# A change to a kernel

A Trainium2 kernel in raw Bass. Each change is traced through the code before it is run; then its result is given, and at the end why.

## The inputs

From the reference program:

~~~python
D_MODEL = 1024
BATCH = 1
SEQ = 512
DEPTH = 2
GRID_W = 64
CTX_LEN = 256
N_Q_HEADS = 8
N_KV_HEADS = 2
GROUP = N_Q_HEADS // N_KV_HEADS
HEAD_DIM = 64
ATTN_WIDTH = N_Q_HEADS * HEAD_DIM
KV_WIDTH = N_KV_HEADS * HEAD_DIM
CONV_WIDTH = D_MODEL - ATTN_WIDTH
IN_WIDTH = ATTN_WIDTH + 2 * KV_WIDTH + 2 * CONV_WIDTH
CONV_KERNEL = 31
CONV_PAD = CONV_KERNEL // 2
WINDOW = 128
BLOCK_Q = 128
SPAN = BLOCK_Q + 2 * WINDOW
D_FF = -(-8 * D_MODEL // (3 * 256)) * 256
ROPE_BASE = 10000.0
ROPE_HALF = HEAD_DIM // 2
ROPE_FREQS = HEAD_DIM // 4
EPS = 1e-6
NEG_INF = -1e30
SCALE = HEAD_DIM ** -0.5
kernel_name = "hybrid_swa_conformer_dit"
_drawn_inputs = setup_inputs
def setup_inputs(seed: int = 0) -> dict:
    key = jax.random.key(seed)
    ks = jax.random.split(key, 20)
    f32 = jnp.float32
    nrm = lambda k, shape, s: jax.random.normal(k, shape, f32) * s
    return {
        "x": nrm(ks[0], (BATCH, SEQ, D_MODEL), 1.0),
        "c": nrm(ks[1], (BATCH, D_MODEL), 1.0),
        "ctx": nrm(ks[2], (BATCH, CTX_LEN, D_MODEL), 1.0),
        "c_ctx": nrm(ks[3], (D_MODEL,), 1.0),
        "w_ada": nrm(ks[4], (DEPTH, D_MODEL, 6 * D_MODEL), D_MODEL ** -0.5),
        "b_ada": nrm(ks[5], (DEPTH, 6 * D_MODEL), 0.02),
        "g_mix": 1.0 + nrm(ks[6], (DEPTH, D_MODEL), 0.05),
        "w_in": nrm(ks[7], (DEPTH, D_MODEL, IN_WIDTH), D_MODEL ** -0.5),
        "attn_sink": nrm(ks[8], (DEPTH, N_Q_HEADS), 1.0),
        "w_dw": nrm(ks[9], (DEPTH, CONV_KERNEL, CONV_WIDTH), CONV_KERNEL ** -0.5),
        "b_dw": nrm(ks[10], (DEPTH, CONV_WIDTH), 0.02),
        "ln_g": 1.0 + nrm(ks[11], (DEPTH, CONV_WIDTH), 0.05),
        "ln_b": nrm(ks[12], (DEPTH, CONV_WIDTH), 0.02),
        "g_attn_out": 1.0 + nrm(ks[13], (DEPTH, ATTN_WIDTH), 0.05),
        "g_conv_out": 1.0 + nrm(ks[14], (DEPTH, CONV_WIDTH), 0.05),
        "w_out": nrm(ks[15], (DEPTH, D_MODEL, D_MODEL), D_MODEL ** -0.5),
        "g_ffn": 1.0 + nrm(ks[16], (DEPTH, D_MODEL), 0.05),
        "w_gate_up": nrm(ks[17], (DEPTH, D_MODEL, 2 * D_FF), D_MODEL ** -0.5),
        "w_down": nrm(ks[18], (DEPTH, D_FF, D_MODEL), D_FF ** -0.5),
        "g_final": 1.0 + nrm(ks[19], (D_MODEL,), 0.05),
    }
def setup_inputs(seed=0):
    import zlib
    import numpy as np
    out = dict(_drawn_inputs(seed))
    spreads = {}
    factors = {'attn_sink': 8.0, 'b_dw': 3.931, 'ln_b': 5.275}
    for name, (base, spread) in spreads.items():
        noise = np.random.default_rng([zlib.crc32(name.encode()), seed]).standard_normal(out[name].shape)
        drawn = base * np.exp(spread * noise) if base else spread * noise
        out[name] = __import__('jax').numpy.asarray(drawn.astype(out[name].dtype))
    for name, factor in factors.items():
        out[name] = (out[name] * factor).astype(out[name].dtype)
    return out
~~~

## The kernel

This version passes the check below. Parts that the changes do not touch are left out, as marked.

~~~python
import math
from contextlib import ExitStack
import numpy as np
import concourse.bass as bass
from concourse import mybir
F32, F32R, BF16 = mybir.dt.float32, mybir.dt.float32r, mybir.dt.bfloat16
ALU, ACT, AX = mybir.AluOpType, mybir.ActivationFunctionType, mybir.AxisListType
P = 128
D = 1024
DT = D // P
DEPTH = 2
N, L = 512, 256
T = N + L
TB, NB, LB = T // P, N // P, L // P
HEADS, KV, HD = 8, 2, 64
GRP = HEADS // KV
AW = HEADS * HD
CW = D - AW
# ... lines 19 to 31 left out
MODS = 6
# ... lines 33 to 48 left out
PHASES = [("u", 4, 8), ("qkv", 3, 8), ("ob", 2, 8), ("oa", 2, 8)]
for c_, k_ in enumerate(CHUNKS):
    PHASES += [(f"gu{c_}", k_, 8), (f"dn{c_}", 4, k_)]
PAIRS_OF = {name_: pairs_ for name_, pairs_, _ in PHASES}
FIRST, USES = {}, {}
# ... lines 54 to 73 left out
class Rows:
    def __init__(self, flat):
        self.flat = flat
    def __getitem__(self, key):
        _, k, cols = key
# ... lines 79 to 81 left out
        self.engine, self.sem, self.n = engine, sem, 0
# ... lines 83 to 86 left out
def hybrid_backbone(nc, x_lat, x_con, params, w_ada_first, w_ada, w_conv, w_mix, w_out, w_gu, w_dn0, w_dn1, w_dn2,
                    rope, ident_in, masks_in, out):
    with ExitStack() as ctx:
        def sb(name, shape, dt=F32):
            return ctx.enter_context(nc.sbuf_tensor(name, shape, dt))
        def sem(name):
            return ctx.enter_context(nc.semaphore(name))
# ... lines 94 to 109 left out
        ssum = sb("ssum", [P, T])
        sq = [sb(f"sq{j}", [P, T]) for j in range(2)]
# ... lines 112 to 119 left out
        mod = sb("mod", [P, DEPTH, MODS * DT, 2])
# ... lines 121 to 127 left out
        mean_col = sb("mean_col", [P, 2])
        ones = sb("ones", [P, P])
        pick = sb("pick_stream", [P, 2, 32])
        per_tok = sb("per_tok", [P, 2, TB])
# ... lines 132 to 139 left out
        eps = sb("eps", [P, 1])
        sb("gap_line_h", [P, LINE])
        with ExitStack() as h_scope:
# ... lines 143 to 153 left out
            with ExitStack() as s:
                conv_high = s.enter_context(nc.sbuf_tensor("conv_high", [P, CT, ZW], F32R))
                conv_low = s.enter_context(nc.sbuf_tensor("conv_low", [P, CT, T], F32R))
                s.enter_context(nc.sbuf_tensor("gap_k_stacked", [P, KV * 2 * T], F32))
                attn_high = s.enter_context(nc.sbuf_tensor("attn_high", [P, CT, T], F32R))
                attn_low = s.enter_context(nc.sbuf_tensor("attn_low", [P, CT, T], F32R))
            with ExitStack() as s:
                s.enter_context(nc.sbuf_tensor("gap_z_conv", [P, CT * (ZW + T)], F32))
                s.enter_context(nc.sbuf_tensor("gap_k", [P, KV * 2 * T + HEADS * T - 2 * SH * RW], F32))
# ... lines 163 to 165 left out
            with ExitStack() as s:
                s.enter_context(nc.sbuf_tensor("gap_conv", [P, CT * (ZW + T)], F32))
                ada_in_u = s.enter_context(nc.sbuf_tensor("ada_in_u", [P, AGW], F32))
            with ExitStack() as s:
                s.enter_context(nc.sbuf_tensor("gap_z_conv_0", [P, CT * ZW + T], F32))
                ada_in_cv = s.enter_context(nc.sbuf_tensor("ada_in_conv", [P, AGW], F32))
            with ExitStack() as s:
                s.enter_context(nc.sbuf_tensor("gap_ff", [P, 2 * max(CHUNKS) * T + 16], F32))
                ada_in_ff = s.enter_context(nc.sbuf_tensor("ada_in_ff", [P, AGW], F32))
            with ExitStack() as s:
                s.enter_context(nc.sbuf_tensor("gap_line", [P, 8], F32))
# ... lines 177 to 183 left out
            with ExitStack() as s:
                s.enter_context(nc.sbuf_tensor("gap_ff_last", [P, 2 * max(CHUNKS) * N], F32))
                xg = s.enter_context(nc.sbuf_tensor("x_final_gain", [P, DT, N], F32))
            ffH, ffL = (aH, lastH), (aL, lastL)
        with ExitStack() as s:
            prob = s.enter_context(nc.sbuf_tensor("prob", [P, 3, 5 * P + 8], F32))
            V = s.enter_context(nc.sbuf_tensor("v_tokens", [P, TB, KV * HD], F32))
            s.enter_context(nc.sbuf_tensor("gap", [P, CT * HW - (5 * P + 8) * 3 - TB * KV * HD], F32))
            aT = s.enter_context(nc.sbuf_tensor("attn_out", [P, CT, T], F32))
            s.enter_context(nc.sbuf_tensor("gap2", [P, CT * (HW - T)], F32))
            PT = s.enter_context(nc.sbuf_tensor("probT", [P, 2, 5, GRP, P], F32))
        bank = ctx.enter_context(nc.psum_tensor("banks", [P, 8, 512], F32))
        wide = bank[:].rearrange("p b n -> p (b n)")
        ADA, SMALL, BC, PTB = 4, 5, 6, 4
# ... lines 198 to 229 left out
        gemm = sem("gemm_tile_done")
        slot_free = [sem(f"slot_read_out{j}") for j in range(2)]
# ... lines 232 to 235 left out
        sum_ok, tok_mm, tok_root = sem("feature_sum_ready"), sem("token_sums_turned"), sem("token_root_done")
        tok_add = sem("token_sum_added")
        diag_ok, bc_ok = sem("diagonal_ready"), sem("stat_broadcast_done")
        sq_ok, sq_used = sem("square_ready"), sem("square_added")
# ... lines 240 to 258 left out
        xg_ok, xg_last, inv_ok = sem("x_gain_ready"), sem("x_gain_last_ready"), sem("token_inverse_ready")
# ... lines 260 to 262 left out
        def col(name, i, layer=0):
            o = (layer * LAYER_COLS if name not in ("g_final", "cond") else 0) + OFF[name] + i
            return par[:, o:o + 1]
# ... lines 266 to 285 left out
        STATS = [(l, s) for l in range(DEPTH) for s in ("n1", "n1c", "mean", "var", "cn", "an", "n2")
# ... lines 287 to 290 left out
        root_index = {s: i for i, s in enumerate([s for s in STATS if s[1] != "mean"])}
# ... lines 292 to 297 left out
        sq_index, n = {}, 0
        for l in range(DEPTH):
            for s, tiles in [("x", DT), ("xc", DT)] * (l == 0) + [("cn", CT), ("an", CT), ("oa", DT), ("dn2", DT)]:
                sq_index[l, s] = n
                n += tiles
        def first_block(key):
            return NB if key[1] == "n1c" else 0
        def last_n1(layer):
            return layer, "n1" if layer else "n1c"
        def token_rows(key, blocks):
            first = BC if key[1] == "var" else SMALL if key in ((0, "n1"), (0, "n1c")) else ADA
            return wide[:, 512 * first:512 * first + P * blocks]
        def turned_roots(key, blocks):
            first = SMALL if key in ((0, "n1"), (0, "n1c")) else BC
            return wide[:, 512 * first:512 * first + P * blocks]
# ... lines 313 to 318 stand in the diff
        def units_before(unit):
            return DT * (unit[0] - 3) + unit[1]
        def gates_before(layer, where):
            return layer * (CT + FT) + (CT if where == "gu" else 0)
        def ada_units(layer, name, block):
            if (layer, name) not in ADA_IN:
                return []
            blocks = 2 * PAIRS_OF[name]
# ... lines 327 to 354 left out
        def _(sp):
# ... lines 356 to 397 left out
            for layer in range(DEPTH):
                for name, pairs, ktiles in PHASES:
# ... lines 400 to 419 left out
                    else:
# ... lines 421 to 425 left out
                            for u in late:
                                load_ada(u)
                        with sp.Fori(int(ahead), pairs) as i:
                            for j in range(2):
# ... lines 430 to 436 stand in the diff
            sp.wait_ge(y_out, 16 * 2 * NB)
        @block.tensor
        def _(pe):
            mm = nc.tensor.matmul
            def ada_unit(unit):
# ... lines 442 to 444 left out
                for q in range(4):
                    last = mm(bank[32 * q:32 * q + 32, ADA, :], cond[:, k, :], tile[:, 512 * q:512 * q + 512],
# ... lines 447 to 482 left out
            def stat_tokens(key, blocks):
# ... lines 484 to 487 left out
                last.then_inc(tok_mm, 1)
            def stat_broadcast(key, blocks):
# ... lines 490 to 493 left out
                else:
                    pe.wait_ge(diag_ok, root_index[key] + 1)
# ... lines 496 to 509 left out
            def tile_product(w, k0_w, slot, ktiles, rhsH, rhsL, k0_rhs, cols, ready=None, after=()):
                for k in range(ktiles):
                    if ready is not None:
                        pe.wait_ge(ready[0], ready[1] + k + 1)
                    for n, (weights, rhs) in enumerate(((wH, rhsH), (wH, rhsL), (wL, rhsH))):
                        for bk, a, b, *to in cols:
                            to = to[0] if to else 0
                            last = mm(bank[:, 2 * slot + bk, to:to + b - a], weights[w][:, k0_w + k, :],
                                      rhs[:, k0_rhs + k, a:b], start=(k == 0 and n == 0),
                                      stop=(k == ktiles - 1 and n == 2))
                    if k == ktiles - 1:
                        last.then_inc(gemm, 1)
                    for at, issue in after:
                        if at == k:
                            issue()
            def gemm_block(layer, name, i, j, ktiles, rhsH, rhsL, cols, ready=None, after=()):
                pe.wait_ge(w_low, i * 2 + (2 * FIRST[layer, name] + j + 1))
                if not isinstance(i, int) or USES[layer, name] + i > 0:
                    pe.wait_ge(slot_free[j], i + USES[layer, name])
                tile_product(j, 0, j, ktiles, rhsH, rhsL, 0, cols, ready, after)
# ... lines 530 to 545 left out
            def last_gu(c):
# ... lines 547 to 549 left out
                for i in range(plain):
                    for j in range(2):
                        after = [(7, lambda: stat_tokens(key, NB))] if i + j == 0 else \
# ... lines 553 to 569 left out
            def context_part(t, k):
# ... lines 571 to 573 left out
                if k == DT - 1:
                    last.then_inc(gemm, 1)
            def phase(layer, name, ktiles, rhsH, rhsL, cols, ready=None, key=None, blocks=TB, first=0):
                pairs = PAIRS_OF[name]
                with_ada = (layer, name) in ADA_IN and name in ON_PE
                after = {0: [], 1: []}
                if (layer, name) in SUM_IN:
                    g = SUM_IN[layer, name]
                    after[1].append((1, lambda: ada_sum(g)))
                    after[1].append((DT - 2, lambda: ada_turn(g)))
                if name == "u" and key is not None:
                    after[1] += [(0, lambda: stat_tokens(key, blocks)), (3, lambda: stat_broadcast(key, blocks))]
                elif key is not None:
                    after[0].append((5 if blocks == TB else 7, lambda: stat_tokens(key, blocks)))
                    after[1].append((0 if blocks == TB else 2, lambda: stat_broadcast(key, blocks)))
# ... lines 589 to 594 stand in the diff
                                   after[j] if i == 0 else ())
                        if with_ada:
                            for u in ada_units(layer, name, 2 * i + j):
                                ada_unit(u)
# ... lines 599 to 607 stand in the diff
                    i, j, m = t // 4, t // 2 % 2, t % 2
                    if m == 0:
                        pe.wait_ge(w_low, 2 * (FIRST[layer, name] + i) + j + 1)
                    if t >= 2 or name == "oa":
                        pe.wait_ge(slot_free[m], USES[layer, name] + t // 2)
                    if name == "ob" and t == 0:
                        pe.wait_ge(conv_lo, CT * (layer + 1))
                    tile_product(j, 4 * m, m, CT, high, low, 0, tok_cols(blocks == TB),
# ... lines 616 to 626 left out
            def attention(layer, blocks):
# ... lines 628 to 630 left out
                def scores(n):
# ... lines 632 to 642 left out
                    elif n in (0, 3):
                        pe.wait_ge(slot_free[n % 2], USES[layer, "ob"])
# ... lines 645 to 702 left out
                after = [(at[0], lambda: scores(0)), (at[1], lambda: scores(1)), (at[2], turn_v)]
                if layer == 0:
                    after.append((3, lambda: ada_turn(ADA_IN[layer, "qkv"])))
                gemm_block(layer, "qkv", 2, 1, DT, hH, hL, mod_cols(blocks == TB), after=after)
                scores(2)
                for n in range(len(order)):
# ... lines 709 to 713 left out
                    if n >= GRP:
                        q = n // GRP - 1
                        for m in range(len(qs[q][2])):
                            if m * GRP // len(qs[q][2]) == n % GRP:
# ... lines 718 to 723 stand in the diff
            def warm_up(n):
                for _ in range(n):
                    mm(bank[:, 3, 0:P], ones[:], ones[:], start=True, stop=True)
            pe.wait_ge(consts, 7)
# ... lines 728 to 784 left out
            for layer in range(DEPTH):
# ... lines 786 to 790 left out
                for i in range(PAIRS_OF["qkv"]):
                    for j in range(2):
# ... lines 793 to 795 left out
                        after = []
# ... lines 797 to 814 left out
                for c, tiles in enumerate(CHUNKS):
                    if layer:
                        last_gu(c)
                    else:
                        phase(layer, f"gu{c}", DT, hH, hL, mod_cols(context), (h_ok, h_index[layer, "n2"]) if c == 0 else None,
                              (layer, "n2") if c == 0 else None, blocks)
# ... lines 821 to 852 stand in the diff
            f = nc.scalar.activation
            def split_high(layer, name, i, j, half=None):
                step = 4 if name in ("oa", "ob") else 2
                done = 2 * USES[layer, name] + (2 * j + 2 if step == 4 else j + 1)
                act.wait_ge(gemm, i * step + done)
                act.wait_ge(raw_in[j], i * 16 + 16 * (FIRST[layer, name] + 2))
                k = ktiles_after(layer, name, i)
                at = slice(0, k) if half is None else slice(k // 2 * half, k // 2 * (half + 1))
                last = f(wH[j][:, at, :], raw[j][:, at, :], ACT.Copy)
                if half in (None, 1):
# ... lines 863 to 865 left out
                f((w_first[:, 0], wH[1][:], wH[0][:])[t], raw[t % 2][:], ACT.Copy).then_inc(w_high, 1)
            def square(series, layer, k, src, at=0):
                n = sq_index[layer, series] + k
                if n >= 2:
                    act.wait_ge(sq_used, n - 1)
# ... lines 871 to 884 stand in the diff
                f(rs[:, at:at + width], turned_roots(key, width // P), ACT.Copy).then_inc(rs_ok, 1)
            def high(k, src, scales, done=high_ok):
                for a, b, scale in scales:
                    last = f(tileH[:, k, hcols(a, b)], src[:, a:b], ACT.Copy, scale=scale)
                last.then_inc(done, 1)
            def shift_high(layer, shift):
                for to in shiftsH:
                    last = f(to, mod[:, layer, shift * DT:(shift + 1) * DT, :], ACT.Copy)
                last.then_inc(sh_high, 1)
            def ada_rows(g):
# ... lines 895 to 897 left out
                f(ada_row[g], bank[:, ADA, :], ACT.Copy).then_inc(ada_rowed, 1)
# ... lines 899 to 910 left out
            def conv_norm(layer, n, width):
# ... lines 912 to 919 left out
                elif n in (18, 19, 20, 21):
                    k = n - 18
                    f(conv_high[:, k, 0:width], cv[:, k, 0:width], ACT.Copy, scale=col("g_conv", k, layer)).then_inc(conv_hi, 1)
            def attention(layer, width):
# ... lines 924 to 926 left out
                def exponential(n):
# ... lines 928 to 932 left out
                    f(prob_place(u, qs[q][2], sink=True), score_place(u, qs[q][2]), ACT.Exp,
                      bias=nmax[:, c:c + 1], accum_out=psums[:, c:c + 1]).then_inc(exp_ok, 1)
# ... lines 935 to 963 left out
            f(ada_row[0][:, 0:D // 4], bank[:, ADA, 0:D // 4], ACT.Copy).then_inc(scale_rowed, 1)
# ... lines 965 to 981 left out
            f(ada_row[0][:, D // 4:D // 2], bank[:, ADA, D // 4:D // 2], ACT.Copy).then_inc(ada_rowed, 1)
            root((0, "n1c"), LB)
            copy_root((0, "n1c"), L)
            for layer in range(DEPTH):
# ... lines 986 to 992 left out
                for i in range(PAIRS_OF["u"]):
# ... lines 994 to 1001 left out
                    act.wait_ge(slot_free[1], USES[layer, "u"] + i + 1)
# ... lines 1003 to 1009 left out
                def swish(k):
                    act.wait_ge(ln_y, CT * layer + k + 1)
                    f(cv[:, k, 0:width], z[:, k, 0:width], ACT.Silu, bias=col("ln_b", k, layer),
                      scale=col("ln_g", k, layer)).then_inc(ln_s, 1)
                early = CT - 1 if context else CT
                for t in range(V_TILE):
# ... lines 1016 to 1019 left out
                    if t == 1:
                        for k in range(CT):
                            act.wait_ge(ln_d, CT * layer + k + 1)
                            f(cv[:, k, 0:width], z[:, k, 0:width], ACT.Square).then_inc(dev_ok, 1)
# ... lines 1024 to 1049 left out
                act.wait_ge(slot_free[0], USES[layer, "qkv"] + 3)
# ... lines 1051 to 1069 left out
                for t in range(DT):
                    if t % 2:
                        split_high(layer, "oa", t // 4, t // 2 % 2)
                    act.wait_ge(slot_free[t % 2], USES[layer, "oa"] + t // 2 + 1)
# ... lines 1074 to 1078 left out
                act.wait_ge(slot_free[1], USES[layer, "gu0"])
                copy_root((layer, "n2"), width)
                for c, tiles in enumerate(CHUNKS):
                    gu, dn = f"gu{c}", f"dn{c}"
                    ff = layer * FT + sum(CHUNKS[:c])
                    def gu_pair(i, first=False):
                        split_high(layer, gu, i, 0)
                        act.wait_ge(slot_free[0], i + (USES[layer, gu] + 1))
# ... lines 1087 to 1094 left out
                    def normal_high(first, last):
                        for k in range(first, last):
                            act.wait_ge(hn_scaled, k + 1)
                            f(hn_high[:, k, :], hn[:, k % HN_RING, :], ACT.Identity,
                              bias=mod[:, layer, 3 * DT + k, 0:1]).then_inc(hn_hi, 1)
                    def gu_normal(i):
                        split_high(layer, gu, i, 0)
                        f(act_out[:, 0:N], bank[:, 0, 0:N], ACT.Silu).then_inc(slot_free[0], 1)
                        split_high(layer, gu, i, 1)
                        act.wait_ge(slot_free[1], i + (USES[layer, gu] + 1))
# ... lines 1105 to 1110 left out
                    else:
# ... lines 1112 to 1115 left out
                        with act.Fori(plain, tiles - 1) as i:
                            gu_normal(i)
                        gu_normal(tiles - 1)
                    def dn_pair(i, more=True, first=False):
                        for j in range(2):
                            if more:
                                split_high(layer, dn, i, j)
                            if first and j == 0 and (layer, dn) in SUM_IN:
# ... lines 1124 to 1129 stand in the diff
                                        last = f(tileH[:, t, hcols(a, b)], x[:, t, a:b], ACT.Copy,
                                                 scale=gain[:, layer + 1, 0, bass.ds(t, 1), v])
                                    last.then_inc(high_ok, 1)
                                act.wait_ge(sq_used, i * 2 + (n + j - 1))
                                f(sq[j][:, 0:width], x[:, t, 0:width], ACT.Square).then_inc(sq_ok, 1)
                                if layer + 1 == DEPTH and t < DT - 1:
                                    f(xg[:, t, :], x[:, t, 0:N], ACT.Copy, scale=col("g_final", t)).then_inc(xg_ok, 1)
                    if c == 2 and layer + 1 == DEPTH:
                        f(psums[:, 0:1], eps[:], ACT.Sqrt)
                    if c == 2 and layer + 1 < DEPTH:
                        act.wait_ge(ada_cols, AG * (layer + 1) + 1)
                        act.wait_ge(gemm, 2 * USES[layer, "dn2"])
                        shift_high(layer + 1, 0)
                    if c < 2:
                        dn_pair(0, first=True)
                        with act.Fori(1, PAIRS_OF[dn] - 1) as i:
                            dn_pair(i)
                    else:
# ... lines 1148 to 1157 stand in the diff
        @block.vector
        def _(dve):
            chain = Chain(dve, dve_self)
            tt, stt, ts = nc.vector.tensor_tensor, nc.vector.scalar_tensor_tensor, nc.vector.tensor_scalar
            def f32(ap):
                return ap.bitcast(F32)
            def split_low(layer, name, i, j, half=None):
                dve.wait_ge(w_high, i * 2 + (2 * FIRST[layer, name] + j + 3))
                k = ktiles_after(layer, name, i)
                at = slice(0, k) if half is None else slice(k // 2 * half, k // 2 * (half + 1))
                last = tt(wL[j][:, at, :], raw[j][:, at, :], f32(wH[j][:, at, :]), ALU.subtract)
                if half in (None, 1):
                    last.then_inc(w_low, 1)
            def add_square(series, layer, k, width, at=0):
                n = sq_index[layer, series] + k
                dve.wait_ge(sq_ok, n + 1)
                total, one = ssum[:, at:at + width], sq[n % 2][:, at:at + width]
                if k:
                    dve.wait_ge(sq_used, n)
                    tt(total, total, one, ALU.add).then_inc(sq_used, 1)
                else:
                    nc.vector.tensor_copy(total, one).then_inc(sq_used, 1)
            def sum_done(series, layer, tiles, at=0):
                dve.wait_ge(sq_used, sq_index[layer, series] + tiles)
                nc.vector.tensor_copy(marks[:, 0:1], ssum[:, at:at + 1]).then_inc(sum_ok, 1)
            def diagonal(key, blocks):
                dve.wait_ge(tok_mm, root_index[key] + 1)
# ... lines 1185 to 1187 left out
                dve.wait_ge(tok_root, root_index[key] + 1)
                nc.vector.reciprocal(per_tok[:, 1, at], per_tok[:, 0, at]).then_inc(diag_ok, 1)
# ... lines 1190 to 1200 left out
            def scale_product(slot, context, place=None):
# ... lines 1202 to 1204 left out
                tt(like(tmp[slot]), src, like(rs), ALU.mult).then_inc(slot_free[slot], 1)
# ... lines 1206 to 1241 left out
            def update(layer, slot, use, gate, t, context):
                dve.wait_ge(slot_free[slot], use)
# ... lines 1244 to 1247 left out
                last.then_inc(slot_free[slot], 1)
            def gate_out(layer, name, t, context):
                n = DT * layer + t
                dve.wait_ge(gemm, 2 * USES[layer, name] + t + 1)
# ... lines 1252 to 1256 left out
                last.then_inc(slot_free[t % 2], 1)
            def attention(layer, width, context):
# ... lines 1259 to 1266 left out
                def invert(n):
                    u, c = unit0 + n, (unit0 + n) % 4
                    dve.wait_ge(exp_ok, u + 1)
                    nc.vector.reciprocal(psums[:, c:c + 1], psums[:, c:c + 1]).then_inc(recip_ok, 1)
# ... lines 1271 to 1275 left out
                def group_out(q):
                    (g, b, _), n = qs[q], group_index[layer, q]
                    dve.wait_ge(pv_ok, n + 1)
                    nc.vector.tensor_copy(aT[:, 2 * g:2 * g + 2, P * b:P * b + P],
                                          bank[:, BC + n % 2, 0:2 * P].rearrange("p (h q) -> p h q", h=2)).then_inc(a_ok, 1)
# ... lines 1281 to 1288 left out
                for n in range(-3, len(order)):
# ... lines 1290 to 1298 left out
                    if n == 15:
                        m = sq_index[layer, "cn"]
                        dve.wait_ge(tok_mm, root_index[layer, "var"] + 1)
                        dve.wait_ge(sq_ok, m + 2)
                        tt(ssum[:, 0:width], sq[m % 2][:, 0:width], sq[(m + 1) % 2][:, 0:width], ALU.add).then_inc(sq_used, 2)
# ... lines 1304 to 1311 left out
                    if n in (22, 23, 24, 25):
                        k = n - 22
                        dve.wait_ge(conv_hi, CT * layer + k + 1)
                        stt(out=conv_low[:, k, 0:width], in0=cv[:, k, 0:width], scalar=col("g_conv", k, layer),
                            in1=f32(conv_high[:, k, 0:width]), op0=ALU.mult, op1=ALU.subtract).then_inc(conv_lo, 1)
# ... lines 1317 to 1320 left out
            def scale_deviation(layer, width):
                dve.wait_ge(bc_ok, stat_index[layer, "var"] + 1)
                for k in range(CT):
                    tt(z[:, k, 0:width], z[:, k, 0:width], wide[:, 512 * BC:512 * BC + width], ALU.mult).then_inc(ln_y, 1)
            def rope_product(layer, t, context):
                dve.wait_ge(gemm, 2 * USES[layer, "qkv"] + t + 1)
# ... lines 1327 to 1331 left out
            def rope_turn(layer, t, context, parts=(0, 1, 2, 3)):
# ... lines 1333 to 1335 left out
                if 0 in parts:
                    if layer + t:
                        dve.wait_ge(r_ok, 5 * layer + ROPE_INDEX[t])
                    dve.wait_ge(slot_free[j], USES[layer, "qkv"] + t // 2 + 1)
# ... lines 1340 to 1413 left out
            for layer in range(DEPTH):
# ... lines 1415 to 1435 left out
                def u_pair(i):
                    use = USES[layer, "u"] + i
                    dve.wait_ge(gemm, 2 * use + 1)
# ... lines 1439 to 1443 left out
                    dve.wait_ge(gemm, 2 * use + 2)
                    scale_product(1, context)
                    split_low(layer, "u", i, 1)
                    dve.wait_ge(slot_free[0], use + 1)
# ... lines 1448 to 1505 left out
                dve.wait_ge(tok_mm, root_index[layer, "cn"] + 1)
# ... lines 1507 to 1510 left out
                for t in range(DT):
# ... lines 1512 to 1516 left out
                    if t == 4:
                        dve.wait_ge(bc_ok, stat_index[layer, "an"] + 1)
                        for k in range(CT):
                            stt(out=aT[:, k, 0:width], in0=aT[:, k, 0:width], scalar=col("g_attn", k, layer),
                                in1=wide[:, 512 * BC:512 * BC + width], op0=ALU.mult, op1=ALU.mult).then_inc(an_ok, 1)
# ... lines 1522 to 1527 left out
                for t in range(DT):
                    dve.wait_ge(gemm, 2 * USES[layer, "oa"] + t + 1)
# ... lines 1530 to 1543 left out
                for c, tiles in enumerate(CHUNKS):
                    gu, dn = f"gu{c}", f"dn{c}"
                    ff = layer * FT + sum(CHUNKS[:c])
                    def gu_pair(i, between=None):
                        dve.wait_ge(gemm, i * 2 + (2 * USES[layer, gu] + 1))
# ... lines 1549 to 1555 left out
                        dve.wait_ge(gemm, i * 2 + (2 * USES[layer, gu] + 2))
                        scale_product(1, context)
                        split_low(layer, gu, i, 1)
                        dve.wait_ge(slot_free[1], i + (USES[layer, gu] + 1))
# ... lines 1560 to 1568 left out
                    def normal_product(first, last):
                        for k in range(first, last):
                            if k >= HN_RING:
                                dve.wait_ge(hn_ok, k - HN_RING + 1)
                            stt(out=hn[:, k % HN_RING, :], in0=x[:, k, 0:N], scalar=gain[:, layer, 1, k, 0:1],
                                in1=rs[:, 0:N], op0=ALU.mult, op1=ALU.mult).then_inc(hn_scaled, 1)
                    def normal_low(first, last):
                        for k in range(first, last):
                            dve.wait_ge(hn_hi, k + 1)
                            stt(out=hn_low[:, k, :], in0=hn[:, k % HN_RING, :], scalar=mod[:, layer, 3 * DT + k, 0:1],
                                in1=f32(hn_high[:, k, :]), op0=ALU.add, op1=ALU.subtract).then_inc(hn_ok, 1)
                    def gu_normal(i):
                        split_low(layer, gu, i, 0)
                        dve.wait_ge(gemm, i * 2 + (2 * USES[layer, gu] + 2))
                        dve.wait_ge(slot_free[0], i + (USES[layer, gu] + 1))
                        tt(tmp[1][:, 0:N], bank[:, 2, 0:N], act_out[:, 0:N], ALU.mult).then_inc(slot_free[1], 1)
# ... lines 1585 to 1588 left out
                    if layer:
# ... lines 1590 to 1593 left out
                        with dve.Fori(plain, tiles - 1) as i:
# ... lines 1595 to 1601 left out
                    if layer == 0 and apart < tiles - 1:
                        with dve.Fori(apart, tiles - 1) as i:
                            gu_pair(i)
                    if layer == 0:
                        gu_pair(tiles - 1)
                    def dn_pair(i, more=True, update_first=False):
                        for j in range(2):
# ... lines 1609 to 1614 stand in the diff
                                split_low(layer, dn, i, j)
                            if isinstance(i, int):
                                for u in ada_units(layer, dn, 2 * i + j):
                                    ada_multiply(u)
                            if c == 2:
                                if layer + 1 < DEPTH:
                                    dve.wait_ge(high_ok, t + (h_index[layer + 1, "n1"] + 1))
                                    for a, b, v in streams(True):
                                        last = stt(out=tileL[:, t, hcols(a, b)], in0=x[:, t, a:b],
                                                   scalar=gain[:, layer + 1, 0, bass.ds(t, 1), v],
                                                   in1=f32(tileH[:, t, hcols(a, b)]), op0=ALU.mult, op1=ALU.subtract)
                                    last.then_inc(h_ok, 1)
                                if not more and j == 1:
                                    break
                                n = sq_index[layer, "dn2"]
                                dve.wait_ge(sq_ok, i * 2 + (n + j + 1))
                                dve.wait_ge(sq_used, i * 2 + (n + j))
                                tt(ssum[:, 0:width], ssum[:, 0:width], sq[j][:, 0:width], ALU.add).then_inc(sq_used, 1)
                    if c == 2:
                        if layer + 1 < DEPTH:
                            shift_low(layer + 1, 0)
                        chain.link(nc.vector.memset(ssum[:, 0:width], 0.0))
                    apart = PAIRS_OF[dn] - 1 if (layer, dn) in ADA_IN else 1
# ... lines 1638 to 1640 left out
                            ada_columns(SUM_IN[layer, dn])
                    if apart < PAIRS_OF[dn] - 1:
                        with dve.Fori(apart, PAIRS_OF[dn] - 1) as i:
                            dn_pair(i)
# ... lines 1645 to 1657 stand in the diff
        @block.gpsimd
        def _(pool):
            chain = Chain(pool, pool_self)
            nc.gpsimd.memset(cond[:], 0.0).then_inc(consts, 1)
            nc.gpsimd.memset(eps[:], EPS).then_inc(consts, 1)
# ... lines 1663 to 1669 left out
            nc.gpsimd.memset(mean_col[:, 0:1], 1.0 / D)
            nc.gpsimd.memset(mean_col[:, 1:2], 1.0 / CW).then_inc(consts, 1)
            def load_conv(layer, k):
                pool.dma_start(wD[:, k % 2].rearrange("p g m -> p (g m)"), w_conv[layer, k]).then_inc(wd_in[k % 2], 16)
            def shift_z(layer, k):
# ... lines 1675 to 1681 left out
                else:
                    pool.wait_ge(gemm, 2 * USES[layer, "u"])
# ... lines 1684 to 1689 left out
            for layer in range(DEPTH):
                if layer:
                    pool.wait_ge(gemm, 2 * USES[layer, "u"])
# ... lines 1693 to 1699 left out
                else:
                    pool.wait_ge(gemm, 4)
# ... lines 1702 to 1714 left out
                nc.gpsimd.tensor_tensor(ssum[:, 0:w], ssum[:, 0:w], cv[:, 3, 0:w], ALU.add).then_inc(conv_sum, 1)
                if layer == 0:
# ... lines 1717 to 1722 left out
                    nc.gpsimd.tensor_tensor(ssum[:, 0:w], ssum[:, 0:w], cv[:, 3, 0:w], ALU.add).then_inc(conv_sum, 1)
                for t in range(DT):
                    pool.wait_ge(slot_free[t % 2], USES[layer, "ob"] + t // 2 + 1)
                    nc.gpsimd.tensor_tensor(x[:, t, 0:w], x[:, t, 0:w], tmp[t % 2][:, 0:w], ALU.add).then_inc(x_added, 1)
# ... lines 1727 to 1730 left out
    blocks = np.stack([np.concatenate([w[:, P * k:P * k + P, o:o + P] for k in ks], axis=2)
                       for o, ks in zip(outs, k_tiles)], axis=1)
    layers, n = blocks.shape[:2]
    return np.ascontiguousarray(blocks.reshape(layers, n // 2, 2, P, -1).transpose(0, 2, 1, 3, 4))
def tile_groups(w, count):
    rows, cols = w.shape
# ... lines 1737 to 1758 left out
    return rope, np.eye(P, dtype=np.float32), masks
def kernel(**inputs):
# ... lines 1761 to 1763 left out
    def cols(v):
# ... lines 1765 to 1772 left out
    q_k_v, half = AW + 2 * KV * HD, AW + 2 * KV * HD + CW
# ... lines 1774 to 1800 left out
~~~

## The check

Each version is built for the chip and then run in the instruction-level simulator with its race detector on. The run must end, and the outputs must be finite and agree with the reference within bounds. A version can fail by a data race, a semaphore race, a deadlock, NaN or inf, wrong values, a read of memory that it has not written, or a refusal by the build. The simulator fills memory that was never written with NaN and refuses most reads of bytes that still belong to an earlier tile.

## Change 1, to the kernel above

~~~diff
--- before.py
+++ after.py
@@ -313,6 +313,8 @@
         def token_mean(key):
             return 1.0 / D if key[1] in ("n1", "n1c", "n2") else 1.0 / CW
         Y_BANKS = [BC, BC + 1, ADA, 1, 3, 0, 2, SMALL]
+        Y_PIECES = [(half, b) for side in range(2) for half in range(2) for b in (2 * side, 2 * side + 1)]
+        SIDE = N // 2
         ADA_IN = {(0, "u"): 1, (0, "qkv"): 2, (0, "gu0"): 3, (0, "gu1"): 4, (0, "dn1"): 5}
         ON_PE = ("u", "qkv")
         SUM_IN, TURN_IN = {(0, "dn0"): 3, (0, "dn1"): 4, (0, "gu2"): 5}, {(0, "qkv"): 1}
@@ -430,7 +432,7 @@
                                 sp.wait_ge(w_low, i * 2 + (2 * base + j - 1))
                                 load_block(i, j)
             for p in range(2 * NB):
-                half, b = divmod(p, NB)
+                half, b = Y_PIECES[p]
                 cols = slice(D // 2 * half, D // 2 * (half + 1))
                 sp.wait_ge(y_scaled[p % 2], p // 2 + 1)
                 sp.dma_start(out[P * b:P * b + P, cols], y_rows[:, b, cols]).then_inc(y_out, 16)
@@ -589,6 +591,7 @@
                 if (layer, name) in TURN_IN:
                     after[name == "u"].append((3, lambda: ada_turn(TURN_IN[layer, name])))
                 loop = not with_ada and name != "u"
+                last_alone = (layer, name) == (DEPTH - 1, "dn2")
                 for i in range(first, 1 if loop else pairs):
                     for j in range(2):
                         gemm_block(layer, name, i, j, ktiles, rhsH, rhsL, cols, ready if i + j == 0 else None,
@@ -599,9 +602,14 @@
                         if (name, 2 * i + j) in CONV_AFTER:
                             conv_tile(layer, CONV_AFTER[name, 2 * i + j])
                 if loop:
-                    with pe.Fori(1, pairs) as i:
+                    with pe.Fori(1, pairs - last_alone) as i:
                         for j in range(2):
                             gemm_block(layer, name, i, j, ktiles, rhsH, rhsL, cols)
+                if last_alone:
+                    gemm_block(layer, name, pairs - 1, 0, ktiles, rhsH, rhsL, cols)
+                    gemm_block(layer, name, pairs - 1, 1, ktiles, rhsH, rhsL, [(0, 0, SIDE)])
+                    tile_product(1, 0, 1, ktiles, rhsH, rhsL, 0, [(1, SIDE, N)],
+                                 after=[(ktiles - 2, lambda: final_sums(0))])
             def out_phase(layer, name, blocks):
                 high, low = (conv_high, conv_low) if name == "ob" else (attn_high, attn_low)
                 for t in range(DT):
@@ -718,6 +726,19 @@
                                 values(q, m)
                 for m in range(len(qs[-1][2])):
                     values(len(qs) - 1, m)
+            def final_sums(side):
+                last_sq = sq_index[DEPTH - 1, "dn2"] + DT
+                pe.wait_ge(sq_used, last_sq - 1)
+                if side:
+                    pe.wait_ge(tok_root, root_index[DEPTH, "n1"] + 1)
+                for b in (2 * side, 2 * side + 1):
+                    mm(bank[:, SMALL, b:b + 1], ssum[:, P * b:P * b + P], mean_col[:, 0:1], start=b == 0, stop=False,
+                       skip_group_check=True)
+                pe.wait_ge(sq_ok, last_sq + side)
+                for b in (2 * side, 2 * side + 1):
+                    last = mm(bank[:, SMALL, b:b + 1], sq[(DT - 1) % 2][:, P * b:P * b + P], mean_col[:, 0:1], start=False,
+                              stop=b == NB - 1, skip_group_check=True)
+                last.then_inc(tok_mm, 1)
             def keep_busy(n):
                 for _ in range(n):
                     mm(bank[:, 3, 0:2 * P], ones[:], cond[:].rearrange("p k v -> p (k v)"), start=True, stop=True)
@@ -821,32 +842,24 @@
                     phase(layer, f"dn{c}", tiles, ffH[layer], ffL[layer], tok_cols(context),
                           (ff_low, layer * FT + sum(CHUNKS[:c])))
             def turn_out(p):
-                half, b = divmod(p, NB)
+                half, b = Y_PIECES[p]
                 if half == 0:
                     pe.wait_ge(xg_ok, DT // 2)
                 else:
                     pe.wait_ge(xg_ok, DT - 1)
-                    pe.wait_ge(xg_last, 1)
-                if Y_BANKS[p] in (0, 2):
-                    pe.wait_ge(slot_free[Y_BANKS[p] // 2], USES[DEPTH - 1, "dn2"] + PAIRS_OF["dn2"])
+                    pe.wait_ge(xg_last, b // 2 + 1)
+                if Y_BANKS[p] in (0, 2, 3):
+                    pe.wait_ge(slot_free[Y_BANKS[p] // 2], USES[DEPTH - 1, "dn2"] + PAIRS_OF["dn2"] + Y_BANKS[p] // 3)
                 if Y_BANKS[p] == SMALL:
-                    pe.wait_ge(tok_root, root_index[DEPTH, "n1"] + 1)
+                    pe.wait_ge(tok_root, root_index[DEPTH, "n1"] + 2)
                 for k in range(DT // 2):
                     last = nc.tensor.transpose(bank[:, Y_BANKS[p], P * k:P * k + P],
                                                xg[:, DT // 2 * half + k, P * b:P * b + P], ident[:])
                 last.then_inc(y_turned, 1)
-            last_sq = sq_index[DEPTH - 1, "dn2"] + DT
-            pe.wait_ge(sq_used, last_sq - 1)
-            for b in range(NB):
-                mm(bank[:, SMALL, b:b + 1], ssum[:, P * b:P * b + P], mean_col[:, 0:1], start=b == 0, stop=False,
-                   skip_group_check=True)
-            turn_out(0)
-            pe.wait_ge(sq_ok, last_sq)
-            for b in range(NB):
-                last = mm(bank[:, SMALL, b:b + 1], sq[(DT - 1) % 2][:, P * b:P * b + P], mean_col[:, 0:1], start=False,
-                          stop=b == NB - 1, skip_group_check=True)
-            last.then_inc(tok_mm, 1)
-            for p in range(1, 2 * NB):
+            for p in range(2):
+                turn_out(p)
+            final_sums(1)
+            for p in range(2, 2 * NB):
                 turn_out(p)
         @block.scalar
         def _(act):
@@ -871,14 +884,15 @@
                 w = src.shape[-1]
                 f(sq[n % 2][:, at:at + w], src, ACT.Square).then_inc(sq_ok, 1)
             def root(key, blocks):
-                if key[0] == DEPTH:
-                    act.wait_ge(tok_mm, root_index[key] + 1)
-                    f(per_tok[:, 0, 0:blocks], bank[:, SMALL, 0:blocks], ACT.Sqrt, bias=eps[:]).then_inc(tok_root, 1)
-                else:
+                if key[0] < DEPTH:
                     act.wait_ge(tok_add, root_index[key] + 1)
                     b = first_block(key)
                     f(per_tok[:, 0, b:b + blocks], tok_sum[:, b:b + blocks], ACT.Sqrt, bias=eps[:], scale=token_mean(key))\
                         .then_inc(tok_root, 1)
+            def final_root(side):
+                act.wait_ge(tok_mm, root_index[DEPTH, "n1"] + 1 + side)
+                at = slice(2 * side, 2 * side + 2)
+                f(per_tok[:, 0, at], bank[:, SMALL, at], ACT.Sqrt, bias=eps[:]).then_inc(tok_root, 1)
             def copy_root(key, width):
                 act.wait_ge(bc_ok, stat_index[key] + 1)
                 at = P * first_block(key)
@@ -1124,6 +1138,8 @@
                                 ada_rows(SUM_IN[layer, dn])
                             if c == 2:
                                 n, t = sq_index[layer, "dn2"], i * 2 + j
+                                if not more and j == 1:
+                                    break
                                 act.wait_ge(slot_free[j], i + (USES[layer, dn] + 1))
                                 if layer + 1 < DEPTH:
                                     for a, b, v in streams(True):
@@ -1148,10 +1164,18 @@
                         for i in range(PAIRS_OF[dn] - 1):
                             dn_pair(i)
                     dn_pair(PAIRS_OF[dn] - 1, more=(layer, c) != (DEPTH - 1, 2))
-            root((DEPTH, "n1"), NB)
-            act.wait_ge(inv_ok, 1)
+            act.wait_ge(sq_used, sq_index[DEPTH - 1, "dn2"] + DT - 2)
+            for side in range(2):
+                act.wait_ge(slot_free[1], USES[DEPTH - 1, "dn2"] + PAIRS_OF["dn2"] + side)
+                at = slice(SIDE * side, SIDE * side + SIDE)
+                f(sq[(DT - 1) % 2][:, at], x[:, DT - 1, at], ACT.Square).then_inc(sq_ok, 1)
+                if side == 0:
+                    final_root(0)
             for p in range(0, 2 * NB, 2):
-                half, b = divmod(p, NB)
+                half, b = Y_PIECES[p]
+                if p == 2:
+                    final_root(1)
+                act.wait_ge(inv_ok, b // 2 + 1)
                 act.wait_ge(y_turned, p + 1)
                 f(y_rows[:, b, D // 2 * half:D // 2 * (half + 1)], bank[:, Y_BANKS[p], :], ACT.Copy,
                   scale=per_tok[:, 1, b:b + 1]).then_inc(y_scaled[0], 1)
@@ -1609,6 +1633,8 @@
                             t = i * 2 + j
                             if more and not update_first:
                                 split_low(layer, dn, i, j)
+                            if not more and j == 1 and layer + 1 == DEPTH:
+                                break
                             dve.wait_ge(gemm, i * 2 + (2 * USES[layer, dn] + j + 1))
                             update(layer, j, i + USES[layer, dn], 5, t, context)
                             if more and update_first:
@@ -1645,13 +1671,29 @@
                     dn_pair(PAIRS_OF[dn] - 1, more=(layer, c) != (DEPTH - 1, 2), update_first=(layer, c) == (0, 2))
                     if c == 2 and layer + 1 < DEPTH:
                         sum_done("dn2", layer, DT)
-            dve.wait_ge(slot_free[1], USES[DEPTH - 1, "dn2"] + PAIRS_OF["dn2"])
-            ts(xg[:, DT - 1, :], x[:, DT - 1, 0:N], col("g_final", DT - 1), None, ALU.mult).then_inc(xg_last, 1)
-            dve.wait_ge(tok_root, root_index[DEPTH, "n1"] + 1)
-            nc.vector.reciprocal(per_tok[:, 1, 0:NB], per_tok[:, 0, 0:NB]).then_inc(inv_ok, 1)
-            dve.wait_ge(inv_ok, 1)
+            def final_update(side):
+                dve.wait_ge(gemm, 2 * (USES[DEPTH - 1, "dn2"] + PAIRS_OF["dn2"]) + side)
+                at = slice(SIDE * side, SIDE * side + SIDE)
+                stt(out=x[:, DT - 1, at], in0=bank[:, 2 + side, 0:SIDE], scalar=mod[:, DEPTH - 1, 6 * DT - 1:6 * DT, 0],
+                    in1=x[:, DT - 1, at], op0=ALU.mult, op1=ALU.add).then_inc(slot_free[1], 1)
+            def final_weight(side):
+                dve.wait_ge(slot_free[1], USES[DEPTH - 1, "dn2"] + PAIRS_OF["dn2"] + side)
+                at = slice(SIDE * side, SIDE * side + SIDE)
+                ts(xg[:, DT - 1, at], x[:, DT - 1, at], col("g_final", DT - 1), None, ALU.mult).then_inc(xg_last, 1)
+            def final_inverse(side):
+                dve.wait_ge(tok_root, root_index[DEPTH, "n1"] + 1 + side)
+                at = slice(2 * side, 2 * side + 2)
+                nc.vector.reciprocal(per_tok[:, 1, at], per_tok[:, 0, at]).then_inc(inv_ok, 1)
+            final_update(0)
+            final_weight(0)
+            final_inverse(0)
+            final_update(1)
+            final_weight(1)
             for p in range(1, 2 * NB, 2):
-                half, b = divmod(p, NB)
+                half, b = Y_PIECES[p]
+                if p == 3:
+                    final_inverse(1)
+                dve.wait_ge(inv_ok, b // 2 + 1)
                 dve.wait_ge(y_turned, p + 1)
                 ts(y_rows[:, b, D // 2 * half:D // 2 * (half + 1)], bank[:, Y_BANKS[p], :], per_tok[:, 1, b:b + 1], None,
                    ALU.mult).then_inc(y_scaled[1], 1)
~~~

### Trace

1. Hunks in diff order.
 - Tables: `Y_PIECES` and `SIDE = 256`.
 - SP: piece order of `y_rows` to `out`.
 - PE `phase`: `last_alone`. The final dn2 tile becomes two products, bank 2 and bank 3, with an extra `gemm` increment.
 - PE `final_sums(side)`: bank SMALL=5, `ssum`, `sq[1]`, `tok_mm`.
 - PE `turn_out`: waits on `xg_last`, `slot_free`, `tok_root`. The tail order also changes.
 - ACT: `root` loses its final case, and `final_root(side)` is new.
 - ACT `dn_pair`: break for tile 7. The tail squares halves and scales even pieces.
 - DVE `dn_pair`: break for tile 7. New `final_update`, `final_weight`, `final_inverse`, and odd pieces.

2. Piece order. `Y_PIECES` expands to (0,0),(0,1),(1,0),(1,1),(0,2),(0,3),(1,2),(1,3). All eight (half, b) pairs occur once. SP, PE, ACT and DVE all index it with the same p. SP waits `y_scaled[p % 2]` for p//2+1, and each engine produces its own parity in rising p. `y_out` still counts 8 DMAs. Closed.

3. PE loop. For (1,"dn2"), `pairs`=4 and `loop` is true, since `ADA_IN` has only layer 0. i=0 is static and `Fori(1, 4 - True)` runs 1 and 2. Then i=3, j=0 is a full block. i=3, j=1 covers columns 0:256 into bank 2, waiting `w_low` and `slot_free[1]` ≥ USES+3, and raises `gemm` to 2(USES+4). The extra `tile_product` with (1,256,512) writes bank 3 columns 0:256, since `to` is 0, and raises `gemm` to 2(USES+4)+1. Its weights are still in `wH[1]`/`wL[1]`. With `more` false there is no later split that could overwrite them. Other phases get `pairs - False`, unchanged.

4. Is bank 3 free without a slot wait? In layer 1 the printed gu_normal uses banks 0 and 2, and dn2 used bank 2 for slot 1. The last earlier bank-3 readers released slot 1 by `slot_free[1]`, which PE has waited past. `keep_busy` and `warm_up` write it from PE itself. Closed.

5. DVE for tile 7. `dn_pair(3, more=False)` updates t=6 and adds its square: it waits `sq_ok` ≥ n+7 and `sq_used` ≥ n+6, giving `sq_used`=n+7. At j=1 it breaks before the gemm wait. `final_update(0)` waits `gemm` ≥ 2(USES+4), which the bank-2 half supplies. It reads `bank[:, 2, 0:256]`. `final_update(1)` waits one more and reads `bank[:, 3, 0:256]` into x columns 256:512. The gate column 6*DT-1 = 47 = 5*8+7 is gate 5, tile 7, stream 0, a [P,1] scalar. There is one PSUM tensor input per instruction, legal for VectorE. While DVE reads bank 2, PE writes banks 3 and 5, so the banks differ.

6. `update` also waits `slot_free[slot]`, while `final_update` does not. Can increments become unordered? PE waited USES+3 before the bank-2 product, and DVE waits on its `gemm`. The second increment follows `final_weight(0)`, which waited USES+4. Both come from DVE. Closed.

7. ACT squares. The break at j=1 leaves `sq_ok`=n+7 and `xg_ok`=7. Before touching `sq[1]`, ACT waits `sq_used` ≥ n+6, the add of tile 5, its last reader. Side 0 waits `slot_free[1]` ≥ USES+4 and gives `sq_ok`=n+8. Side 1 waits USES+5 and gives n+9. `final_sums` waits last_sq-1 = n+7 on `sq_used`, and last_sq+side = n+8, n+9 on `sq_ok`. Side 1 writes columns 256:512, and PE read 0:256: disjoint.

8. Is there a cycle through `final_sums(0)`, issued inside the bank-3 product after k = ktiles-2? It needs t=6 added (`gemm` of j=0) and the half-0 square, which needs the bank-2 half. PE has already issued both. It does not need the unfinished bank-3 group. `tok_mm`+1 then frees `final_root(0)`, `tok_root`+1 frees `final_inverse(0)`, and DVE reaches `final_update(1)`. PE finishes k = ktiles-1 meanwhile. No cycle.

9. Second side. PE issues `turn_out(0)` and `turn_out(1)` (`xg_ok` ≥ 4), then `final_sums(1)`, which waits `tok_root`+1 and `sq_ok` n+9. ACT squares side 1 before its piece loop, so that comes. ACT p=0 needs `inv_ok` 1 and `y_turned` 1. At p=2 `final_root(1)` needs `tok_mm`+2, given before PE's `turn_out(2)`. DVE p=1 needs `y_turned` 2. At p=3 `final_inverse(1)` needs `tok_root`+2. PE p=7 needs `tok_root`+2. ACT p=4 needs `inv_ok` 2, given by DVE before its p=3 scaling. No cycle.

10. PSUM bits in bank 5. The b=0 matmul has start true and clears the whole bank's bits over four quadrants. b=1 overwrites on a clear bit, and the squares add. Columns 2 and 3 stay clear, so side 1's `start=False` products overwrite, then add. The open group in bank 3 is untouched, because the Trainium skill's PSUM page confines the clear to the addressed bank.

11. Is ACT's read of columns 0:2 before any `stop` a fault? The PSUM page allows a synchronised read of a partial sum, says stop has no observable effect, and these matmuls carry `skip_group_check=True`. The values in columns 0:2 are complete by then. PE does not write bank 5 again before `tok_root`+1, so no bank collision either. What the group check would add is not printed.

12. Transposes and banks: p=0..7 use 6, 7, 4, 1, 3, 0, 2, 5. Bank 3 (p=4) waits `slot_free[1]` ≥ USES+4+1, after `final_update(1)`. Bank 0 waits `slot_free[0]` ≥ USES+4. Bank 2 waits `slot_free[1]` ≥ USES+4, after `final_update(0)`. Bank 5 waits both roots. Half 1 needs `xg_ok` 7 and `xg_last` b//2+1: b=0,1 read xg tile 7 columns 0:256 (side 0), and b=2,3 read 256:512 (side 1). Each fits.

13. Same-engine reads on DVE. `final_weight` waits `slot_free[1]` on the update's own increment, and the scaled pieces wait `inv_ok` before using `per_tok[:, 1]` as a pointer scalar. ACT also waits `inv_ok`. This covers the stale-scalar hazard of the VectorE page.

14. Aliasing. xg tile 7 columns 0:256 are now written while the bank-3 product still reads `ffH`/`ffL`. `gap_ff_last` reserves 2*max(CHUNKS)*N words ahead of `xg`, and ACT already wrote tiles 0 to 6 during dn2. The place of `y_rows` is left out. Its first write follows `y_turned` ≥ 1, after all gemm products, but may run beside `final_weight(1)` and `final_sums(1)`, readers of x, `ssum` and `sq`. `ssum` and `sq` are allocated by the outer `sb`; x's line is left out. No printed line shows an overlap.

15. Weighing. Counts, banks, halves and queue orders agree. The riskiest new access is ACT's read of bank 5 between the two `final_sums`, ordered by `tok_mm` one way and by `pe.wait_ge(tok_root, root_index[DEPTH, "n1"] + 1)` the other. Residual doubt lies in the group check and the unseen `y_rows` placement. The forecast is a pass.

Verdict before the run: it passes the check (chance of passing: 85 in 100).

### Result

The version passed the check. It also gave the right result on a Trainium2 chip.

## Why change 1 passed

A near version failed with a data race:

~~~text
PsumBankConflict: PSUM bank conflict (core 0): DVE READ(banks) and the earlier PE WRITE(banks) both use PSUM bank 2, partitions 0-31, and nothing orders them: the earlier instruction is PE instruction #8296 and engine DVE is only synchronized with PE instructions through #8281.
Prior Instruction I-6968 :  PE Matmult out=[dt.float32@banks_set+1280:[[4096, 128], [1, 256]]] in=[dt.float32r@ff_last_high_set+2304:[[4096, 128], [1, 256]], dt.float32r@w_low1_set+512:[[1024, 128], [1, 128]]] start_tensor_calc=False stop_tensor_calc=False tile_size=(128, 128) tile_position=(0, 0) 
[cut]
~~~

From that version to this one:

~~~diff
--- before.py
+++ after.py
@@ -609,5 +609,5 @@
                     gemm_block(layer, name, pairs - 1, 0, ktiles, rhsH, rhsL, cols)
                     gemm_block(layer, name, pairs - 1, 1, ktiles, rhsH, rhsL, [(0, 0, SIDE)])
-                    tile_product(1, 0, 1, ktiles, rhsH, rhsL, 0, [(0, SIDE, N, SIDE)],
+                    tile_product(1, 0, 1, ktiles, rhsH, rhsL, 0, [(1, SIDE, N)],
                                  after=[(ktiles - 2, lambda: final_sums(0))])
             def out_phase(layer, name, blocks):
@@ -730,4 +730,6 @@
                 last_sq = sq_index[DEPTH - 1, "dn2"] + DT
                 pe.wait_ge(sq_used, last_sq - 1)
+                if side:
+                    pe.wait_ge(tok_root, root_index[DEPTH, "n1"] + 1)
                 for b in (2 * side, 2 * side + 1):
                     mm(bank[:, SMALL, b:b + 1], ssum[:, P * b:P * b + P], mean_col[:, 0:1], start=b == 0, stop=False,
@@ -847,6 +849,6 @@
                     pe.wait_ge(xg_ok, DT - 1)
                     pe.wait_ge(xg_last, b // 2 + 1)
-                if Y_BANKS[p] in (0, 2):
-                    pe.wait_ge(slot_free[Y_BANKS[p] // 2], USES[DEPTH - 1, "dn2"] + PAIRS_OF["dn2"] + Y_BANKS[p] // 2)
+                if Y_BANKS[p] in (0, 2, 3):
+                    pe.wait_ge(slot_free[Y_BANKS[p] // 2], USES[DEPTH - 1, "dn2"] + PAIRS_OF["dn2"] + Y_BANKS[p] // 3)
                 if Y_BANKS[p] == SMALL:
                     pe.wait_ge(tok_root, root_index[DEPTH, "n1"] + 2)
@@ -1673,5 +1675,5 @@
                 dve.wait_ge(gemm, 2 * (USES[DEPTH - 1, "dn2"] + PAIRS_OF["dn2"]) + side)
                 at = slice(SIDE * side, SIDE * side + SIDE)
-                stt(out=x[:, DT - 1, at], in0=bank[:, 2, at], scalar=mod[:, DEPTH - 1, 6 * DT - 1:6 * DT, 0],
+                stt(out=x[:, DT - 1, at], in0=bank[:, 2 + side, 0:SIDE], scalar=mod[:, DEPTH - 1, 6 * DT - 1:6 * DT, 0],
                     in1=x[:, DT - 1, at], op0=ALU.mult, op1=ALU.add).then_inc(slot_free[1], 1)
             def final_weight(side):
~~~

The easiest place to break was the split of the last dn2 tile: DVE begins `final_update(0)` on the first half while PE is still multiplying the second. `tile_product(1, 0, 1, ktiles, rhsH, rhsL, 0, [(1, SIDE, N)], ...)` puts the second half at `2 * slot + bk` = bank 3, columns 0:256. `final_update(side)` reads `bank[:, 2 + side, 0:SIDE]`. DVE's wait on `gemm` ≥ 2(USES+4) orders the bank-2 products before its read of bank 2, and PE does not touch that bank again before `turn_out(6)`, which waits for `slot_free[1]`.

The near version wrote the second half with `(0, SIDE, N, SIDE)`. The message's PE output offset +1280 is 2·512+256: bank 2, column 256. DVE read the same bank, synchronised with PE only through #8281 while the write was #8296. The columns were disjoint, but the rule, from the message and the Trainium skill's PSUM page, goes by bank and quadrant, not address.

Two lines differ likewise for banks 5 and 3. `if side: pe.wait_ge(tok_root, root_index[DEPTH, "n1"] + 1)` keeps `final_sums(1)` off bank 5 until `final_root(0)` has read it. `Y_BANKS[p] in (0, 2, 3)` with `+ Y_BANKS[p] // 3` makes `turn_out(4)` wait for the increment of `final_update(1)`, which reads bank 3; `final_sums(1)`, issued before it, already waits for a square that follows that increment. Removing either alone was not run.

The trace in hindsight. Steps 3 and 5 decided it: the halves sit in banks 2 and 3, and DVE reads each after its own `gemm` increment. Steps 11 and 12 close the other two bank risks. Step 11's doubt about the group check and step 14's about the placement of `y_rows` and `x`, which rested on left-out lines, are settled for this build and run by the pass; the right result on the chip agrees. Step 4 relied on left-out readers of bank 3.

To carry over. When a matmul output tile is split so that another engine can start on the first part, check that the remaining part is written to a different PSUM bank (or quadrant), and that each later reuse of those banks waits for the last reader; disjoint columns are not enough.
